# A change to a kernel

A Trainium2 kernel in raw Bass. Each change is traced through the code before it is run; then its result is given, and at the end why.

## The inputs

From the reference program:

~~~python
D_MODEL = 1024
BATCH = 1
SEQ = 256
DEPTH = 2
GRID_W = 64
CTX_LEN = 256
CHUNK = 64
GLA_HEADS = 4
GLA_DK = 64
GLA_DV = 128
GLA_GATE_RANK = 16
GLA_GATE_TAU = 16.0
ATT_Q_HEADS = 8
ATT_KV_HEADS = 2
ATT_HEAD_DIM = 64
ATT_GROUP = ATT_Q_HEADS // ATT_KV_HEADS
ROPE_AXIS_DIM = ATT_HEAD_DIM // 2
ROPE_THETA = 10000.0
Q_BLOCK = 128
HGRN_HEADS = 8
HGRN_DF = 128
HGRN_DV = D_MODEL // HGRN_HEADS
D_FF = ((8 * D_MODEL + 3 * 256 - 1) // (3 * 256)) * 256
EVEN_SIZES = (GLA_HEADS * GLA_DK, GLA_HEADS * GLA_DK, GLA_HEADS * GLA_DV, GLA_HEADS * GLA_DV, 2 * GLA_GATE_RANK,
              ATT_Q_HEADS * ATT_HEAD_DIM, ATT_KV_HEADS * ATT_HEAD_DIM, ATT_KV_HEADS * ATT_HEAD_DIM)
ODD_SIZES = (HGRN_HEADS * HGRN_DF,) * 3 + (HGRN_HEADS * HGRN_DV,) * 2
EVEN_MIX = GLA_HEADS * GLA_DV + ATT_Q_HEADS * ATT_HEAD_DIM
ODD_MIX = HGRN_HEADS * HGRN_DV
N_EVEN = (DEPTH + 1) // 2
N_ODD = DEPTH // 2
EPS = 1e-6
ADA_CHUNKS = 6
H_A = 8
Q_LORA = 256
KV_LORA = 128
NOPE_DIM = 64
def setup_inputs(seed=0):
    out = dict(first_inputs(seed))
    for name, value in second_inputs(seed + 1).items():
        if name != "x":
            out[name + "_2"] = value
    return out
def setup_inputs(seed=0):
    import zlib
    import numpy as np
    out = dict(_drawn_inputs(seed))
    spreads = {}
    factors = {'norm_post_mix': 3.748,
     'norm_pre_ffn': 3.39,
     'norm_post_ffn': 4.23,
     'gla_b_gate': 8.0,
     'gla_out_norm': 5.585,
     'att_q_norm': 8.0,
     'att_k_norm': 8.0,
     'hgrn_lower_bounds': 8.0,
     'hgrn_out_norm': 6.597,
     'norm1_g_2': 8.0,
     'norm2_g_2': 6.705,
     'mla_q_norm_g_2': 8.0,
     'mla_w_uq_2': 4.082,
     'mla_kv_norm_g_2': 8.0,
     'mla_qn_g_2': 8.0,
     'mla_kn_g_2': 8.0,
     's5_a_re_f_2': 64.0,
     's5_a_im_f_2': 59.496,
     's5_b_re_f_2': 64.0,
     's5_b_im_f_2': 64.0,
     's5_c_re_f_2': 64.0,
     's5_c_im_f_2': 64.0,
     's5_log_dt_f_2': 64.0,
     's5_a_re_b_2': 64.0,
     's5_a_im_b_2': 59.832,
     's5_b_re_b_2': 64.0,
     's5_b_im_b_2': 64.0,
     's5_c_re_b_2': 64.0,
     's5_c_im_b_2': 64.0,
     's5_log_dt_b_2': 64.0}
    for name, (base, spread) in spreads.items():
        noise = np.random.default_rng([zlib.crc32(name.encode()), seed]).standard_normal(out[name].shape)
        drawn = base * np.exp(spread * noise) if base else spread * noise
        out[name] = jnp.asarray(drawn.astype(out[name].dtype))
    for name, factor in factors.items():
        out[name] = (out[name] * factor).astype(out[name].dtype)
    return out
~~~

## The kernel

This version passes the check below. Parts that the changes do not touch are left out, as marked.

~~~python
from contextlib import ExitStack
import itertools
import math
import numpy as np
import concourse.bass as bass
from concourse import mybir
F32 = mybir.dt.float32
F32R = mybir.dt.float32r
U8 = mybir.dt.uint8
ALU = mybir.AluOpType
ACT = mybir.ActivationFunctionType
AX = mybir.AxisListType
D = 1024
KT = 8
T = 512
TC = 256
# ... lines 17 to 22 left out
    at = 0
# ... lines 24 to 39 left out
    at = 0
# ... lines 41 to 47 left out
    early, at = at, stay
# ... lines 49 to 53 left out
NSTAY, NEARLY, NLATE = _cst_layout()
NCST = NSTAY + 3200
# ... lines 56 to 59 left out
    def then_inc(self, sem, step):
        return self
BLANK = Blank()
class Events:
    def __init__(self, nc, ctx):
        self.nc, self.ctx = nc, ctx
        self.sems, self.n, self.at, self.bank, self.ends = {}, {}, {}, {}, {}
# ... lines 67 to 71 left out
    def up(self, name, key, step):
# ... lines 73 to 79 left out
class Engine:
    def __init__(self, p, name, e, core=None, stage="start"):
        self.p, self.E, self.name, self.e, self.stage = p, p.E, name, e, stage
        self.core = {"seen": {}, "table": None, "turn": {}, "free": {}, "frees": {}} if core is None else core
        self.kind = stage.split(".")[-1]
        self.own = None
    def on(self, stage):
        return type(self)(self.p, self.name, self.e, self.core, stage)
    def sig(self, *key, bank=None):
        name = f"{self.kind}_{self.name}"
        n = self.E.up(name, (self.stage,) + key if key else None, 1)
        self.own = (name, n)
        if self.E.counting:
            self.E.ends[self.stage, self.name] = (name, n)
        if bank is not None:
            self.E.bank[(self.stage,) + key] = bank
        return self.E.sem(name), 1
    def wait_ge(self, *key, of=None):
        key = (of or self.stage,) + key if key else None
        if key is None:
            if self.own is not None:
                self._wait(*self.own)
            return None
        if key in self.E.at or not self.E.counting:
            self._wait(*self.E.at[key])
        return self.p.ps[self.E.bank[key]] if key in self.E.bank else None
# ... lines 106 to 110 left out
    def fence(self, *stages):
        for (stage, _), (name, n) in list(self.E.ends.items()):
            if stage in stages and not self.E.counting:
                self._wait(name, n)
        self.core["free"], self.core["turn"] = {}, {}
    def clear(self):
        self.core["free"], self.core["turn"] = {}, {}
class Pe(Engine):
    def mm(self, out, w, x, start, stop):
        if self.e is None:
            return BLANK
        return self.e.matmul(out, w, x, start=start, stop=stop, skip_group_check=True)
# ... lines 123 to 126 left out
    def tr(self, out, a):
        if self.e is None:
            return BLANK
        return self.e.transpose(out, a, self.p.c("ident"))
# ... lines 131 to 141 left out
class Vec(Engine):
    def tt(self, out, a, b, op):
        return BLANK if self.e is None else self.e.tensor_tensor(out, a, b, op)
    def mul(self, out, a, b):
        return self.tt(out, a, b, ALU.mult)
# ... lines 147 to 150 left out
    def ts(self, out, a, s1, op0, s2=None, op1=None):
        if self.e is None:
            return BLANK
        return self.e.tensor_scalar(out, a, s1, None, op0) if op1 is None else self.e.tensor_scalar(out, a, s1, s2, op0, op1)
    def stt(self, out, a, s, b, op0, op1):
        return BLANK if self.e is None else self.e.scalar_tensor_tensor(out=out, in0=a, scalar=s, in1=b, op0=op0, op1=op1)
# ... lines 157 to 164 left out
    def scan(self, out, a, b, op=ALU.add):
# ... lines 166 to 175 left out
    def act(self, out, a, func, scale=1.0, bias=0.0, accum=None):
        self.table(func)
        if self.e is None:
            return BLANK
        if accum is None:
            return self.e.activation(out, a, func, bias=bias, scale=scale)
        return self.e.activation(out, a, func, bias=bias, scale=scale, accum_out=accum)
    def copy(self, out, a, scale=None):
        if self.e is None:
            return BLANK
        return self.e.activation(out, a, ACT.Copy) if scale is None else self.e.activation(out, a, ACT.Copy, scale=scale)
# ... lines 187 to 215 left out
        self.X = sb("X", [128, KT, T])
        self.H = sb("H", [128, KT, T])
# ... lines 218 to 221 left out
        self.RS = sb("RS", [128, T])
# ... lines 223 to 234 left out
        self.PS = ctx.enter_context(nc.psum_tensor("ps", [128, 8, 512], F32))
        self.ps = [self.PS[:, i, :] for i in range(8)]
# ... lines 237 to 240 left out
    def v(self, name, i=0, n=1):
        a, _ = VEC[name]
        return self.vec[:, a + i:a + i + n]
    def c(self, name, n=None, p0=0, p1=128):
        a, w = CST[name]
        return self.cst[p0:p1, a:a + (w if n is None else n)]
# ... lines 247 to 266 left out
    def __init__(self, room, at=0, end=None):
        self.room, self.at, self.end = room, at, end
# ... lines 269 to 287 left out
    def act(self, act):
        act = act.on(self.name)
        act.wait_ge("vec")
        act.act(self.e, self.src, ACT.Exp, scale=-1.0).then_inc(*act.sig("exp"))
# ... lines 292 to 306 left out
class Mods:
    def __init__(self, p, n, W, bias, blk, l, pre, post, pre2, post2, pause, bufs, more_bufs=None, kn=2):
# ... lines 309 to 311 left out
        self.bias = VEC[bias][0] + 48 * l
        self.M, self.CO = p.MM[n % 2], p.COS[n % 2]
        self.loads = 3 * self.nq
        self.at = [bufs[g % len(bufs)] if g < 4 or more_bufs is None else more_bufs[g % len(more_bufs)] for g in range(self.loads)]
# ... lines 316 to 331 left out
    def wait_co(self, e, j):
        e.wait_ge("co", of=self.name(self.rows[j][0]))
# ... lines 334 to 371 left out
    def act(self, act, parts=(0, 1, 2)):
        for r in parts:
            for _ in range((self.nq - 1) * (1 + self.pause) + 1):
                yield
            self.copy_act(act, r)
            for _ in range(self.pause):
                yield
            yield
            yield
            yield
    def cols_dve(self, dve, r):
        p, M, e = self.p, self.M, dve.on(self.name(r))
        e.wait_ge("turned")
# ... lines 385 to 390 left out
        for j, (part, idx, name, one) in enumerate(self.rows):
# ... lines 392 to 406 left out
class Norm:
    def __init__(self, p, stage, n0, j, shift, mods, x=None, context=None, two=False):
        self.p, self.stage, self.n0, self.j, self.shift, self.mods = p, stage, n0, j, shift, mods
        self.x, self.bank = x, 6 if x is None else 0 if x[0] != "odd.res" else 3
        self.context, self.two = context, two
        self.s0 = n0 if context is None else TC
        self.first = p.room(11264, T)
    def coeffs(self, t, w):
        return self.mods.CO[:, self.j, w, t:t + 1], self.mods.M[:, 8 * self.shift + t, w:w + 1]
    def pe(self, pe):
        p, a = self.p, self.s0
        pe.vacant(self.bank)
        for t in range(1, KT, 2) if self.two else range(KT):
            pe.wait_ge("two" if self.two else "sq", t)
# ... lines 421 to 424 left out
    def pool(self, pool):
        if self.two:
            for t in range(1, KT, 2):
                pool.wait_ge("sq", t)
                a, b = self.p.H[:, t - 1, self.n0:T], self.p.H[:, t, self.n0:T]
                pool.add(a, a, b).then_inc(*pool.sig("two", t))
    def context_act(self, act):
        p, act = self.p, act.on(self.stage)
        act.wait_ge(*self.context[1:], of=self.context[0])
        for t in range(KT):
            act.act(p.H[:, t, 0:TC], p.X[:, t, 0:TC], ACT.Square).then_inc(*act.sig("csq", t))
# ... lines 436 to 442 left out
    def context_root(self, act, ps):
        p, act = self.p, act.on(self.stage)
        act.wait_ge("csum")
        act.act(p.RS[:, 0:TC], ps[:, TC:T], ACT.Ln, scale=1.0 / D, bias=p.eps()).then_inc(*act.sig("clnsum"))
        act.wait_ge("clnsum")
        act.act(p.RS[:, 0:TC], p.RS[:, 0:TC], ACT.Exp, scale=-0.5).then_inc(*act.sig("crstd"))
    def head_act(self, act, meanwhile=None):
        p, a, rs = self.p, self.s0, self.p.RS[:, self.s0 - self.n0:T - self.n0]
        for t in range(KT):
            if self.x is not None:
                act.wait_ge(*self.x[1:], t, of=self.x[0])
            act.act(p.H[:, t, a:T], p.X[:, t, a:T], ACT.Square).then_inc(*act.sig("sq", t))
# ... lines 455 to 457 left out
        act.act(rs, p.ps[self.bank][:, 0:T - a], ACT.Ln, scale=1.0 / D, bias=p.eps()).then_inc(*act.sig("lnsum"))
        act.wait_ge()
        act.act(rs, rs, ACT.Exp, scale=-0.5).then_inc(*act.sig("rstd"))
    def act_shift(self, act, t):
        p, n0 = self.p, self.n0
        act.wait_ge("xn", t)
        for w, a, b in halves(n0):
            sc, sh = self.coeffs(t, w)
            i = act.act(p.H[:, t, a:b], p.H[:, t, a:b], ACT.Identity, scale=sc, bias=sh)
        i.then_inc(*act.sig("h", t))
# ... lines 468 to 478 left out
    def dve_one(self, dve, t):
        p, n0, n = self.p, self.n0, T - self.n0
        dve.mul(p.H[:, t, n0:T], p.X[:, t, n0:T], p.RS[:, 0:n]).then_inc(*dve.sig("xn", t))
    def dve_shift(self, dve, t):
        p, n0 = self.p, self.n0
        self.mods.wait_co(dve, self.j)
        dve.wait_ge("xn", t)
        for w, a, b in halves(n0):
            sc, sh = self.coeffs(t, w)
            i = dve.ts(p.H[:, t, a:b], p.H[:, t, a:b], sc, ALU.mult, sh, ALU.add)
        i.then_inc(*dve.sig("h", t))
# ... lines 490 to 493 left out
    def act_part(self, act, k):
        p, n0, n = self.p, self.n0, T - self.n0
        act.wait_ge("h", k)
        act.copy(p.HP[:, 0, k, 0:n], p.H[:, k, n0:T]).then_inc(*act.sig("hi", k))
    def dve_part(self, dve, k):
# ... lines 499 to 501 left out
        dve.sub(p.HP[:, 1, k, 0:n], p.H[:, k, n0:T], p.HP[:, 0, k, 0:n].bitcast(F32)).then_inc(*dve.sig("hp", k))
    def flow_act(self, act, pieces):
# ... lines 504 to 506 left out
        for t in range(KT):
            if t == 0:
                act.wait_ge("xn", 0)
                for w, a, b in halves(self.n0):
                    sc, sh = self.coeffs(0, w)
# ... lines 512 to 519 left out
    def flow_dve(self, dve, pieces):
# ... lines 521 to 523 left out
        for t in range(KT):
            if t == 0:
                dve.mul(self.first[:, 0:T - n0], p.X[:, 0, n0:T], p.RS[:, 0:T - n0]).then_inc(*dve.sig("xn", 0))
                self.mods.wait_co(dve, self.j)
                dve.wait_ge("xn", 0)
                for w, a, b in halves(n0):
                    sc, sh = self.coeffs(0, w)
                    i = dve.ts(p.H[:, 0, a:b], self.first[:, a - n0:b - n0], sc, ALU.mult, sh, ALU.add)
                i.then_inc(*dve.sig("h", 0))
                continue
            self.dve_one(dve, t)
            if t % 2 == 0:
                self.dve_shift(dve, t)
            if t:
                self.dve_part(dve, t - 1)
            if t == 2:
                pieces.norm_dve(dve, 1)
# ... lines 541 to 546 stand in the diff
        self.groups = ((0, 1), (2, 3), (4, 5), (6, 7)) if down.add else ((0, 1, 2, 3, 4, 5), (6, 7))
        self.bank = 0 if down.banks is None else 4
        self.late = 6 if n0 == 0 else 8
        self.context = None
    def pe(self, pe):
# ... lines 552 to 556 left out
        for g, group in enumerate(self.groups):
            pe.wait_ge("added", group[-1])
            i = pe.mm(p.ps[self.bank][:, 0:n], p.c("ones"), self.sq[:, group[0], 0:n], g == 0, g == len(self.groups) - 1)
# ... lines 560 to 569 left out
    def gate_act(self, act, t):
# ... lines 571 to 573 left out
        y, Y = self.src_of(t), self.down.Y
# ... lines 575 to 578 left out
    def gate_dve(self, dve, t):
        self.mods.wait_co(dve, self.j)
        dve.wait_ge("sq", t)
        y, Y = self.src_of(t), self.down.Y
# ... lines 583 to 586 left out
    def act(self, act):
        p, n0, n, act = self.p, self.n0, T - self.n0, act.on(self.name)
        for t in range(KT):
            if self.down.add:
                act.wait_ge("y", t)
            else:
                act.wait_ge("sum", self.down.c, t, of=self.src)
            act.act(self.sq[:, t, 0:n], self.src_of(t), ACT.Square).then_inc(*act.sig("sq", t))
        for t in range(4, self.late):
            self.gate_act(act, t)
        act.wait_ge("sumsq")
        rs = p.RS[:, n0:T]
        act.act(rs, p.ps[self.bank][:, 0:n], ACT.Ln, scale=1.0 / D, bias=p.eps()).then_inc(*act.sig("lnsum"))
        act.wait_ge("lnsum")
        act.act(rs, rs, ACT.Exp, scale=-0.5).then_inc(*act.sig("rstd"))
        for t in range(self.late, KT):
            self.gate_act(act, t)
        if self.context is not None:
            self.context.context_root(act, p.ps[self.bank])
# ... lines 606 to 613 left out
    def block(self, e, t):
        p, n0, Y = self.p, self.n0, self.down.Y
        e.wait_ge("rstd")
        e.wait_ge("gated", t)
        e.mul(Y[:, t, :], Y[:, t, :], p.RS[:, n0:T]).then_inc(*e.sig("yn", t))
        e.wait_ge("yn", t)
        e.add(p.X[:, t, n0:T], p.X[:, t, n0:T], Y[:, t, :]).then_inc(*e.sig("x", t))
    def dve(self, dve):
        n, Y, dve = T - self.n0, self.down.Y, dve.on(self.name)
# ... lines 623 to 625 left out
        for t in range(KT):
            if self.down.add:
                ps = dve.wait_ge("sum", self.down.c, t, of=self.src)[:, 0:n]
                dve.add(Y[:, t, :], ps, Y[:, t, :]).then_inc(*dve.sig("y", t))
# ... lines 630 to 637 left out
class Pieces:
# ... lines 639 to 657 left out
    def act_part(self, act, x):
        if x < len(self.list):
# ... lines 660 to 663 left out
            elif self.prior is not None:
                act.wait_ge("used", max(y for y in range(len(self.prior.list)) if y % 4 == x), of=self.prior.name)
# ... lines 666 to 703 left out
def out_loads(W, order):
    def load(ks):
        part = lambda i: lambda s: s[:, 1024 * i:1024 * i + 1024]
# ... lines 707 to 762 left out
        for a, (kind, c0, m, at, _) in enumerate(blocks):
# ... lines 764 to 812 left out
        b, ps = e.take()
# ... lines 814 to 817 left out
    def act(self, e):
        u = self.u
        ps = e.wait_ge("out", u, 0)
        for g in range(2):
            for h in range(2):
                i = e.copy(self.keys[64 * h:64 * h + 64, g, :], ps[64 * g:64 * g + 64, :])
        i.then_inc(*e.sig("taken", u, 0))
        ps = e.wait_ge("out", u, 1)
        e.copy(self.wide, ps[:, :]).then_inc(*e.sig("taken", u, 1))
        ps = e.wait_ge("out", u, 2)
        e.copy(self.z, ps[:, :]).then_inc(*e.sig("taken", u, 2))
    def turned_act(self, e):
        ps = e.wait_ge("turned")
        e.copy(self.values.rearrange("p j x -> p (j x)"), ps[:, :]).then_inc(*e.sig("values"))
class Down:
    def __init__(self, p, c, kt, n, x, bufs, Y, add=False, last=False, resid=None, banks=None):
        self.p, self.c, self.kt, self.n, self.x, self.bufs, self.Y, self.add, self.last, self.resid = p, c, kt, n, x, bufs, Y, add, last, resid
# ... lines 835 to 839 left out
    def row_pe(self, pe, k, y, ts=tuple(range(KT))):
# ... lines 841 to 878 left out
    def act(self, act, ahead, ready, beside=()):
        beside = iter(beside)
        for k in range(self.kt):
            next(ahead)
            self.act_part(act, k + 3, ready)
            next(beside, None)
        self.end_act(act)
# ... lines 886 to 917 left out
class OutProj:
    def __init__(self, p, n, W, MIX, n0, norm, mods, order, ready, prior=None, free=None, banks=None):
# ... lines 920 to 940 left out
    def row_pe(self, pe, k):
        ts = tuple(range(KT)) if k or self.down.banks else (3, 4, 5, 0, 1, 2, 6, 7)
# ... lines 943 to 948 left out
    def act(self, act, x0, k0):
        for k in range(KT):
            self.some_act(act, [k] if k >= x0 else [], [k] if k >= k0 else [])
        self.down.end_act(act.on(self.name))
        if self.resid:
            self.resid.act(act)
# ... lines 955 to 960 left out
class Swiglu:
    def __init__(self, p, l, n0, x, mods, prep=None):
        self.p, self.name, self.x, self.n0, self.n, self.prep = p, f"ffn{l}.up", x, n0, T - n0, prep
# ... lines 964 to 970 left out
        Y = p.H[:, :, n0:T]
# ... lines 972 to 981 left out
        self.norm = Norm(p, self.name, n0, 2, 3, mods, x)
# ... lines 983 to 1006 left out
    def act(self, act):
        n, e = self.n, act.on(self.name)
        self.norm.flow_act(e, self.pieces)
        ahead = self.pieces.act_ahead(e)
        for c, (a, b) in enumerate(self.parts):
            ready = lambda e, k, a=a: e.wait_ge("taken", (a + k) // 2, 2 * (k % 2) + 1)
            for g in range(a // 2, b // 2):
                for _ in range(4):
                    next(ahead)
                if g == b // 2 - 1:
                    self.downs[c].begin_act(e, ready)
                for m in range(2):
                    ps = e.wait_ge("out", g, 2 * m)
                    if g:
                        e.wait_ge("taken", g - 1, 2 * m + 1)
                    e.act(self.tmp[m], ps[:, 0:n], ACT.Silu).then_inc(*e.sig("taken", g, 2 * m))
            self.downs[c].act(e, ahead, ready, self.end_act(act) if self.down.c == c else ())
        self.resid.act(act)
# ... lines 1025 to 1054 left out
    def __init__(self, p, l, n0, x, mods, prep=None):
        self.p, self.name, self.x, self.n0, self.n, self.prep = p, f"mlp{l}.up", x, n0, T - n0, prep
# ... lines 1057 to 1070 left out
        self.norm = Norm(p, self.name, n0, 2, 3, mods, x, two=n0 == 0)
# ... lines 1072 to 1090 left out
    def act(self, act):
        n, e = self.n, act.on(self.name)
        self.norm.flow_act(e, self.pieces)
        ahead = self.pieces.act_ahead(e)
        for c, (a, b) in enumerate(self.parts):
            ready = lambda e, k, a=a: e.wait_ge("squared", a + k)
            for g in range(a // 4, b // 4):
                for _ in range(4):
                    next(ahead)
                if g == b // 4 - 1:
                    self.downs[c].begin_act(e, ready)
                if c and g == a // 4:
                    e.wait_ge("xp", c - 1, self.downs[c - 1].kt - 1)
                for m in range(4):
                    ps = e.wait_ge("out", g, m)
                    e.act(self.G[:, 4 * g + m - a, :], ps[:, 0:n], ACT.Relu).then_inc(*e.sig("taken", g, m))
            self.downs[c].act(e, ahead, ready)
# ... lines 1108 to 1131 left out
    def __init__(self, p, name, loads, mods, outs, x=None, context=None):
        self.p, self.name, self.outs, self.early = p, name, outs, x is None
        self.pieces = Pieces(p, name, loads)
        self.norm = Norm(p, name, 0, 0, 0, mods, x, context)
# ... lines 1136 to 1153 left out
    def act(self, e):
        if self.early:
            self.norm.mods.wait_co(e, self.norm.j)
            for t in range(KT):
                if t % 2 == 1:
                    self.norm.act_shift(e, t)
                if t in self.FIRST:
                    self.pieces.act_part(e, self.FIRST.index(t))
                self.norm.act_part(e, t)
        else:
            self.norm.flow_act(e, self.pieces)
        ahead = self.pieces.act_ahead(e)
        small = None
        for u, (kind, outs) in enumerate(self.outs):
            for _ in range(4):
                next(ahead)
            if kind == "small":
                small = outs
                small.act(e)
                continue
            if small is not None and u == small.u + 1:
                small.turned_act(e)
            for a, out in enumerate(outs):
                ps = e.wait_ge("out", u, a)
                if kind == "narrow":
                    rows, _, m, at, dst = out
                    i = e.copy(dst, ps[:, 0:m] if rows == "tokens" else ps[at:m, :])
                else:
                    dst, func, scale = out
                    i = e.act(dst, ps[:, :], func, scale=scale)
                i.then_inc(*e.sig("taken", u, a))
# ... lines 1185 to 1202 left out
class Levels:
    def __init__(self, p, tag, before, q, ks, F, c0, nc, scale, heads, bufs, lo, hi, ready):
        self.p, self.tag, self.before, self.q, self.ks, self.F, self.c0, self.nc = p, tag, before, q, ks, F, c0, nc
        self.scale, self.heads, self.bufs, self.lo, self.hi, self.ready = scale, heads, bufs, lo, hi, ready
# ... lines 1207 to 1219 left out
    def products_pe(self, pe, m):
        nc, tag = self.nc, self.tag
        E, U, V = self.bufs[m % 2]
# ... lines 1223 to 1241 left out
    def decay_act(self, act, n):
        E = self.bufs[n % 2][0]
        act.wait_ge("split", self.tag, n)
        act.act(E, E, ACT.Exp, scale=self.scale).then_inc(*act.sig("E", self.tag, n))
    def act(self, act):
        for n in range(self.N + 2):
            if n < self.N:
                self.decay_act(act, n)
            yield
    def keys_pool(self, pool, m):
        tag, nc, c0, nz = self.tag, self.nc, self.c0, self.N
        E, U, V = self.bufs[m % 2]
# ... lines 1254 to 1287 left out
    def split_dve(self, dve, n):
        tag, nc, c0, nz = self.tag, self.nc, self.c0, self.N
        L = LEVELS[n]
        E = self.bufs[n % 2][0]
# ... lines 1292 to 1297 left out
        F = self.F
        both = lambda x, step, w: bass.AP(x.tensor, x.offset, [list(x.ap[0]), [step, 2], [2 * L, 64 * nc // L], w])
# ... lines 1300 to 1304 left out
    def queries_dve(self, dve, m):
        E, U, V = self.bufs[m % 2]
# ... lines 1307 to 1328 left out
class Across:
    def __init__(self, p, tag, before, q, ks, F, q0, nq, scale, W, Q, heads, chunks, lo, hi):
        self.p, self.tag, self.before, self.q, self.ks, self.F, self.q0, self.nq = p, tag, before, q, ks, F, q0, nq
        self.scale, self.W, self.Q, self.heads, self.chunks, self.lo, self.hi = scale, W, Q, heads, chunks, lo, hi
# ... lines 1333 to 1375 left out
    def groups(self, h):
        pb, sz = self.heads[h][0:2]
        K = lambda s, j: self.W[s][pb:pb + sz, 128 * j:128 * j + 128]
        X = lambda s, j: self.W[2 + s][pb:pb + sz, j, :]
# ... lines 1380 to 1389 left out
        for a, part in enumerate(self.groups(h)):
# ... lines 1391 to 1399 left out
        for a, part in enumerate(self.groups(h)):
# ... lines 1401 to 1406 left out
class Folded(Levels):
# ... lines 1408 to 1417 left out
        b, ps = pe.take(self.lo, self.hi)
# ... lines 1419 to 1428 left out
        b, ps = pe.take(self.lo, self.hi)
# ... lines 1430 to 1434 left out
    def decay_act(self, act, n):
        E = self.buf(n)
        act.wait_ge("split", self.tag, n)
        act.act(E, E, ACT.Exp).then_inc(*act.sig("E", self.tag, n))
    def split_dve(self, dve, n):
        tag, nc, c0 = self.tag, self.nc, self.c0
        L, E, F, K = LEVELS[n], self.buf(n), self.F, self.K
# ... lines 1442 to 1445 left out
        both = lambda x, step, w: bass.AP(x.tensor, x.offset, [list(x.ap[0]), [step, 2], [2 * L, 64 * nc // L], w])
# ... lines 1447 to 1452 left out
    def queries_dve(self, dve, m):
        E = self.buf(m)
# ... lines 1455 to 1493 left out
        b, ps = pe.take(self.lo, self.hi) if self.hi else (self.lo, self.p.ps[self.lo])
# ... lines 1495 to 1497 left out
    def act(self, act, *key):
        self.square(act, *key)
        self.root(act)
    def square(self, act, *key):
        ps = act.wait_ge(*key)
# ... lines 1503 to 1505 left out
        ps = act.wait_ge("osum", self.tag)
        act.act(r, ps[:, self.sums], ACT.Ln, scale=1.0 / 128, bias=self.p.eps()).then_inc(*act.sig("oln", self.tag))
        act.wait_ge()
        act.act(r, r, ACT.Exp, scale=-0.5).then_inc(*act.sig("or", self.tag))
    def dve(self, dve, *key):
        ps = dve.wait_ge(*key)
# ... lines 1512 to 1522 left out
        b, ps = pe.take(self.lo, self.hi)
# ... lines 1524 to 1529 left out
        ps = act.wait_ge("hsum", self.tag)
# ... lines 1531 to 1533 left out
    def act(self, act):
        self.square(act)
        self.root(act)
# ... lines 1537 to 1545 left out
        b, ps = pe.take(self.lo, self.hi)
# ... lines 1547 to 1550 left out
        ps = dve.wait_ge("rot", self.tag)
# ... lines 1552 to 1558 left out
        self.p, self.tag, self.units, self.scale, self.st = p, tag, units, scale, st
# ... lines 1560 to 1656 left out
class Even:
    LAG = 4
    def __init__(self, p, mods, next_mods, before, params):
        self.p, self.mods, self.more, self.before, self.params = p, mods, next_mods, before, params
        io = p.io
        W = io["even_w_in"][0]
# ... lines 1663 to 1685 left out
        self.F = [low(2, 4, 128) for _ in range(2)]
# ... lines 1687 to 1705 left out
        spare = Place(lambda at, *shape: shaped(p.cst, at, NCST, shape), NEARLY)
# ... lines 1707 to 1904 left out
    def act(self, act):
        e = act.on("even.in")
        e.fence(*self.before)
        self.proj.act(e)
        act.fence("even.in")
        g, a, A = act.on("even.gla"), act.on("even.att"), self.attend
        for s in range(self.steps):
            t, t1, t2, n, n1 = self.unit(s), self.unit(s - 1), self.unit(s - 2), self.item(s), self.item(s - 1)
            mods, r, k = self.late_mods(s)
            if k == 3:
                mods.copy_act(act, r)
            if n is not None:
                self.square_act(a, n)
            if n1 is not None:
                self.root_act(a, n1)
            self.gates_act(g, s)
            if t1 is not None:
                A.copy_one(a, t1, 0)
            if t is not None:
                A.exps(a, t)
            if t2 is not None:
                A.gather(a, t2)
            if self.halving(s):
                m, h = self.halving(s)
                self.levels[m].decay_act(g, h)
            self.linear_act(g, s)
            if t1 is not None:
                A.copy_one(a, t1, 1)
            if s >= self.steps - 3:
                self.out.some_act(act, *self.EARLY[s - self.steps + 3])
        self.out.act(act, 3, 5)
# ... lines 1936 to 1978 left out
class Odd:
    def __init__(self, p, mods, next_mods, before):
        self.p, self.mods, self.more, self.before = p, mods, next_mods, before
        W = self.W = p.io["odd_w_in"][0]
        self.norm = Norm(p, "odd.in", 0, 0, 0, mods, ("ffn0.res", "x"))
# ... lines 1984 to 2112 left out
        e, S = act.on("odd.proj"), self.sets[h % 2]
# ... lines 2114 to 2137 left out
        p, e, S = self.p, dve.on("odd.proj"), self.sets[h % 2]
# ... lines 2139 to 2172 left out
        b, ps = e.take(6, 7)
# ... lines 2174 to 2220 left out
    def pe(self, pe):
# ... lines 2222 to 2226 left out
        more = self.more.pe(pe)
# ... lines 2228 to 2236 left out
    def act(self, act):
        e = act.on("odd.in")
        self.norm.flow_act(e, self.pieces)
        ahead = self.pieces.act_ahead(e)
        for u in range(2):
            for _ in range(4):
                next(ahead)
            for a in range(4):
                ps = e.wait_ge("out", u, a)
                e.copy(self.V[:, 4 * u:4 * u + 4, a, :], ps[:, :].rearrange("p (h x) -> p h x", h=4)).then_inc(*e.sig("taken", u, a))
        e.wait_ge("lbmax")
        e.act(self.ex, self.ex, ACT.Exp).then_inc(*e.sig("lbexp"))
        more = self.more.act(act)
        together(self.pieces_act(ahead), self.project_act(act, 0))
        for h in range(8):
            together(*([self.pieces_act(ahead)] if h < 7 else []), self.out_act(act, h), self.mix_act(act, h),
                     self.cross_act(act, h), self.read_act(act, h - 1), *([self.project_act(act, h + 1)] if h < 7 else []), steps(more, 11))
        together(self.read_act(act, 7), more)
        self.out.act(act, 10, 7)
    def dve(self, dve):
# ... lines 2257 to 2262 left out
        more = self.more.dve(dve)
# ... lines 2264 to 2271 left out
class Mla:
    LAG = 5
    def __init__(self, p, mods, next_mods, before):
        self.p, self.mods, self.more, self.before = p, mods, next_mods, before
        io = p.io
        W = io["w_in_2"][0]
# ... lines 2278 to 2317 left out
        self.F, self.Rv = p.H[:, 7, :], p.H[:, 3, :]
# ... lines 2319 to 2708 left out
    def act(self, act):
        e = act.on("params.prep")
        e.wait_ge("ldt")
        e.act(self.dt, self.ldt[:, 2], ACT.Exp).then_inc(*e.sig("dt"))
        e.wait_ge("re")
        e.act(self.mag, self.re, ACT.Exp).then_inc(*e.sig("mag"))
        e.act(self.out[:, :, 512:544], self.re, ACT.Exp, scale=4.0).then_inc(*e.sig("r4"))
        e.wait_ge("th")
        e.act(self.s, self.th, ACT.Sin).then_inc(*e.sig("sin"))
        e.act(self.x, self.th, ACT.Abs).then_inc(*e.sig("abs"))
        e.wait_ge("quarter")
        e.act(self.c, self.x, ACT.Sin).then_inc(*e.sig("cos"))
# ... lines 2721 to 2805 left out
class S5Prepare:
# ... lines 2807 to 2837 left out
    def load_half(self, e, fh, n):
        src = self.p.io["s5m"][self.d][2 * n:2 * n + 2, :, 16 * fh:16 * fh + 16, :]
        e.dma(self.src.rearrange("p (i q x) -> p i q x", i=2, q=16), src.rearrange("i p q x -> p i q x")).then_inc(*e.full("full_prep", "src", fh, n))
    def load_tables(self, e, fh):
        u = 2 * self.d + fh
        C, A = self.params.tabC, self.params.tabA
        e.dma(self.C.rearrange("p i q n -> p i (q n)"), C[:, :, 256 * u:256 * u + 256]).then_inc(*e.full("full_tabc", "C", fh))
        e.dma(self.A.rearrange("p i q n -> p i (q n)"), A[:, :, 128 * u:128 * u + 128]).then_inc(*e.full("full_taba", "A", fh))
    def store(self, e, fh, what, n):
# ... lines 2847 to 2853 left out
        e.wait_ge("block", fh, what)
        e.dma(to, self.out[n % 2].rearrange("p (i n) -> p i n", i=2)).then_inc(*e.full(f"full_out{n % 2}", "stored", n))
    def transfers(self, e):
        at = self.ends()[0]
        yield 0
        e.wait_ge("stored", of="params.prep")
# ... lines 2860 to 2886 left out
    def work(self, e):
# ... lines 2888 to 2892 left out
        for fh in range(2):
            for what in self.ORDER:
# ... lines 2895 to 2900 left out
                if kind == "W":
                    e.wait_ge("src", fh, 0)
                    todo = cmul(e, [fj(half(out, i)) for i in range(2)], self.pw(64 * (3 - k), fh), src, t)
                elif kind == "P":
                    e.wait_ge("C", fh)
                    e.wait_ge("A", fh)
# ... lines 2907 to 2910 left out
                elif k == 0:
                    e.wait_ge("src", fh, 1)
# ... lines 2913 to 2920 left out
                e.E.at[e.stage, "block", fh, what] = e.own
                n += 1
                yield
    def conjugate(self, e, out):
        im = self.src[:, 512:1024]
        e.wait_ge()
        e.ts(im, im, -1.0, ALU.mult).then_inc(*e.sig())
        e.wait_ge()
        e.copy(out, self.src).then_inc(*e.sig())
        yield
# ... lines 2931 to 2940 stand in the diff
        self.LWflat = [p.slots[3][:, 0:2048], spare(2048)]
        cst = spare(1024)
# ... lines 2943 to 2948 stand in the diff
        self.V = [place(2, 2048) for _ in range(2)]
        self.T1, self.T2 = place(2048), place(2048)
        self.r4 = p.RW[:, 0:64].rearrange("p (d q) -> p d q", d=2)
        last = place(1024)
        self.W, self.W3 = p.slots[0][:, 0:3072], [cst, p.slots[0][:, 3072:4096], last]
        self.Pf = [p.slots[1 + i] for i in range(2)]
        self.LW = [z.rearrange("p (f t x) -> p f t x", f=4, t=4) for z in self.LWflat]
        self.Y = p.slots[3][:, 2048:4096].rearrange("p (f n) -> p f n", f=8)
# ... lines 2957 to 2960 left out
        self.pieces = Pieces(p, "s5.glu", [self.glu_load(g) for g in range(4)], (1, 2, 0, 3))
        self.pieces.free = self.place_free
        self.then = None
    def glu_load(self, g):
        W = self.p.io["s5_w_glu_2"][0]
        view = lambda h: lambda s: s[:, 2048 * h:2048 * h + 2048].rearrange("p (k n) -> p k n", k=KT)
        return 4096, [(view(h), W[:, c:c + 256].rearrange("(k p) n -> p k n", p=128)) for h, c in ((0, D + 256 * g), (1, 256 * g))]
    def place_free(self, e, x):
        e.wait_ge("y", 2, 3, of="s5.scan")
        e.wait_ge("bu", 3, 3, 1, of="s5.scan")
# ... lines 2971 to 2977 left out
    def Wt(self, u, s, i, f):
        buf, at = (self.W3[u % 3], 0) if s == 3 else (self.W, 1024 * s)
        return buf[:, at + 512 * i + 128 * f:at + 512 * i + 128 * f + 128]
    def sp(self, sp):
# ... lines 2982 to 2984 left out
        def load_W(u):
            if u == 0:
                e.slot_free(0)
            else:
                e.wait_ge("turned", u - 1, 2, 1)
            e.dma(self.W, params.W[u][:, 0:3072]).then_inc(*e.full("full_slot0", "W", u))
            if u == 3:
                e.wait_ge("turned", 0, 3, 1)
# ... lines 2993 to 3004 left out
        def load_last_CA():
            e.wait_ge("turned", 3, 2, 1)
# ... lines 3007 to 3025 left out
        for s, key in enumerate((("y", 3, 3), ("scanned", 2), ("scanned", 3))):
            e.slot_until(s, ("s5.scan", key))
        e.slot_until(3, ("s5.glu", ("g", 7)))
        self.pieces.sp(sp.on("s5.glu"))
    def turn_pe(self, e, u):
        e.wait_ge("W", u)
        for i in range(2):
            for s in range(4):
                if s == 3:
# ... lines 3035 to 3041 stand in the diff
        if u:
            e.wait_ge("bu", u - 1, 3, 1)
        for i in range(2):
            for s in range(4):
                ps = e.wait_ge("turned", u, s, i)
                e.copy(self.Wb[:, :, s, i, :], ps[:, :].rearrange("p (f x) -> p f x", f=4)).then_inc(*e.sig("Wb", u, s, i))
                yield
    def inputs_pe(self, e, u):
        d, fh = divmod(u, 2)
        U = self.p.H
        for i in range(2):
            e.wait_ge("Wb", u, 3, i)
            bs = [e.take(4 * i, 4 * i + 4) for j in range(4)]
            for f in range(4):
# ... lines 3056 to 3067 stand in the diff
                            m.then_inc(*e.sig("bu", u, j, i, bank=b))
                            e.until(b, "V", u, j, i)
    def inputs_act(self, e, u):
# ... lines 3071 to 3076 left out
    def scan_dve(self, e, u):
        d, fh = divmod(u, 2)
# ... lines 3079 to 3094 left out
        e.copy(v3(Vi), self.r4[:, d, 16 * fh:16 * fh + 16].unsqueeze(2).broadcast_to([128, 16, 128])).then_inc(*e.sig())
# ... lines 3096 to 3099 left out
        e.scan(Vr, Vi, T1).then_inc(*e.sig())
        e.wait_ge()
        e.scan(T1, Vi, T2).then_inc(*e.sig())
# ... lines 3103 to 3111 left out
    def response_pe(self, e, u):
        fh = u % 2
        e.wait_ge("CA", u)
        e.wait_ge("W3", u)
        for f in range(4):
            b, ps = e.take(0, 4)
# ... lines 3118 to 3128 stand in the diff
        if u >= 2:
            e.wait_ge("y", u - 2, 3)
        else:
            e.wait_ge("LW0", u)
        for f in range(4):
            ps = e.wait_ge("resp", u, f)
            for j in range(4):
                js = slice(32 * j, 32 * j + 32)
                i = e.copy(self.LW[u % 2][js, f, :, js], ps[js, 0:128].rearrange("p (t x) -> p t x", x=32))
            i.then_inc(*e.sig("LW", u, f))
    def outputs_pe(self, e, u):
        d, fh = divmod(u, 2)
        U = self.p.H
        for k in range(KT):
            e.wait_ge("h", k, of="s5.in")
        XX = [self.v3(self.V[u % 2][:, 1, :]), self.v3(self.V[u % 2][:, 0, :])]
        outs = []
# ... lines 3146 to 3153 stand in the diff
            for tau in range(1 - d, 4):
                e.mm(o[:, tau:4, :], self.LW[u % 2][:, f, tau, :], lat[:, 0:4 - tau, :], tau == 1 - d, False)
        e.wait_ge("scanned", u)
        for f, (b, o) in enumerate(outs):
            for s in range(4):
                for i in range(2):
                    for j in range(4):
                        q = 4 * j + f
                        m = e.mm(o[32 * j:32 * j + 32, s, :], self.CA[u // 3][i][s + 1][:, j, f, :], XX[i][:, q, 63:127], False, s == 3 and i == 1)
            m.then_inc(*e.sig("y", u, f, bank=b))
            e.until(b, "Y", u, f)
    def collect_act(self, e, u):
        if u == 2:
            e.wait_ge("y", 2, 3)
        for f in range(4):
            o = e.wait_ge("y", u, f)[:, 0:256]
            if u == 2:
                e.copy(self.Y2[:, f, :], o).then_inc(*e.sig("Y", u, f))
# ... lines 3172 to 3189 stand in the diff
            if u == 3:
                e.E.at[e.stage, "all", F] = e.E.at[e.stage, "Y", u, f]
    def pe(self, pe):
        p, e = self.p, pe.on("s5.in")
        self.norm.pe(e)
        self.turn_pe(pe.on("s5.scan"), 0)
        e = pe.on("s5.scan")
        for step in self.ORDER:
            what, u = step.split()
            if what == "turn":
                self.turn_pe(e, int(u))
            elif what == "inputs":
                self.inputs_pe(e, int(u))
            elif what == "response":
# ... lines 3204 to 3225 left out
    def act(self, act):
# ... lines 3227 to 3235 left out
        for step in self.ORDER:
            what, u = step.split()
# ... lines 3238 to 3247 left out
        for f in range(8):
            e.wait_ge("all", f, of="s5.scan")
            e.act(self.G[:, f, :], self.Y[:, f, :], ACT.Gelu_apprx_tanh).then_inc(*e.sig("g", f))
# ... lines 3251 to 3266 left out
    def dve(self, dve):
        p, e = self.p, dve.on("s5.scan")
        e.fence("1.prep")
        for u in range(2):
            e.fill(self.LWflat[u]).then_inc(*e.sig("LW0", u))
        self.norm.dve(dve.on("s5.in"))
        g = dve.on("s5.glu")
        for step in self.ORDER:
# ... lines 3275 to 3282 stand in the diff
                for k in range(4):
                    self.glu_dve(g, k)
                self.pieces.dve_part(g, 0)
# ... lines 3286 to 3291 left out
        for g in range(4):
            for y in range(4 * g, 4 * g + 4):
                self.pieces.dve_part(e, y + 3)
            for x in (2 * g, 2 * g + 1):
                ps = e.wait_ge("za", x)
                e.wait_ge("sg", x)
                e.mul(self.O[:, x, :], ps[:, 0:TC], self.sgm[x % 2]).then_inc(*e.sig("o", x))
                e.wait_ge("o", x)
                X = p.X[:, x, TC:T]
# ... lines 3301 to 3306 stand in the diff
    def __init__(self, p, mods, even, params):
        self.start, self.mods, self.norm, self.params = Start(p), mods, even.proj.norm, params
    def sp(self, sp):
# ... lines 3310 to 3314 left out
    def pe(self, pe):
        self.start.pe(pe)
        self.norm.pe(pe.on(self.norm.stage))
        together(self.mods.pe(pe, (0,)))
    def act(self, act):
        self.start.act(act)
        self.params.act(act)
        act.on(Start.name).wait_ge("x")
        self.norm.head_act(act.on(self.norm.stage))
        together(self.mods.act(act, (0,)))
# ... lines 3325 to 3332 left out
class Last:
    def __init__(self, p, before):
        self.p, self.before = p, before
    def sp(self, sp):
        e = sp.on("end.store")
        for a in range(0, KT, 2):
            e.wait_ge("y", 0, a + 1, of=self.before)
            e.dma(self.p.io["outX"][:, a:a + 2], self.p.X[:, a:a + 2, TC:T]).then_inc(*e.full("stored", "out", a))
# ... lines 3341 to 3465 left out
def program(nc, p):
# ... lines 3467 to 3487 left out
    _, _, ffn0, odd, ffn1, mla, mlp0, s5, mlp1 = stages
# ... lines 3489 to 3533 left out
~~~

## The check

Each version is built for the chip and then run in the instruction-level simulator with its race detector on. The run must end, and the outputs must be finite and agree with the reference within bounds. A version can fail by a data race, a semaphore race, a deadlock, NaN or inf, wrong values, a read of memory that it has not written, or a refusal by the build. The simulator fills memory that was never written with NaN and refuses most reads of bytes that still belong to an earlier tile.

## Change 1, to the kernel above

~~~diff
--- before.py
+++ after.py
@@ -541,6 +541,31 @@
             if t == 4:
                 pieces.norm_dve(dve, 2)
         self.dve_part(dve, KT - 1)
+class ByFour(Norm):
+    @staticmethod
+    def turned(x):
+        return x.rearrange("p (n s) -> p s n", s=4)
+    def part(self, t, w):
+        return self.p.H[:, t, :].rearrange("p (s g n) -> p s g n", s=4, g=2)[:, :, 1 - w]
+    def dve_one(self, dve, t):
+        p = self.p
+        h = p.H[:, t, :].rearrange("p (s n) -> p s n", s=4)
+        dve.mul(h, self.turned(p.X[:, t, :]), self.turned(p.RS[:, :])).then_inc(*dve.sig("xn", t))
+    def act_shift(self, act, t):
+        act.wait_ge("xn", t)
+        for w in range(2):
+            sc, sh = self.coeffs(t, w)
+            h = self.part(t, w)
+            i = act.act(h, h, ACT.Identity, scale=sc, bias=sh)
+        i.then_inc(*act.sig("h", t))
+    def dve_shift(self, dve, t):
+        self.mods.wait_co(dve, self.j)
+        dve.wait_ge("xn", t)
+        for w in range(2):
+            sc, sh = self.coeffs(t, w)
+            h = self.part(t, w)
+            i = dve.ts(h, h, sc, ALU.mult, sh, ALU.add)
+        i.then_inc(*dve.sig("h", t))
 class Resid:
     def __init__(self, p, name, down, src, n0, j, mods, sq):
         self.p, self.name, self.down, self.src, self.n0, self.j, self.mods, self.sq = p, name, down, src, n0, j, mods, sq
@@ -2931,10 +2956,10 @@
 class S5:
     ORDER = ("inputs 0", "response 0", "turn 1", "inputs 1", "turn 2", "scan 0", "outputs 0", "collect 0",
              "inputs 2", "response 1", "turn 3", "scan 1", "outputs 1", "collect 1", "inputs 3", "response 2", "response 3", "scan 2",
-             "outputs 2", "collect 2", "skip 3", "scan 3", "add 2", "outputs 3", "collect 3")
+             "outputs 2", "collect 2", "scan 3", "add 2", "outputs 3", "collect 3")
     def __init__(self, p, mods, before, params):
         self.p, self.mods, self.before, self.params = p, mods, before, params
-        self.norm = Norm(p, "s5.in", 0, 0, 0, mods, ("mlp0.up", "y", 1), two=True)
+        self.norm = ByFour(p, "s5.in", 0, 0, 0, mods, ("mlp0.up", "y", 1), two=True)
         spare = Place(lambda at, *shape: shaped(p.cst, at, NCST, shape), 256)
         place = Place(p.room)
         self.CAflat = place(5120)
@@ -2943,6 +2968,7 @@
         one, four = (lambda z, k=k: z.rearrange("p (k j f x) -> p k j f x", k=k, j=4, f=4) for k in (1, 4))
         self.CA4 = [[self.CAflat[:, 2560 * i:2560 * i + 2048] for i in range(2)], [p.slots[0][:, 2048 * i:2048 * i + 2048] for i in range(2)]]
         self.CA1 = [[self.CAflat[:, 2560 * i + 2048:2560 * i + 2560] for i in range(2)], [spare(512), p.RS[:, :]]]
+        self.skip = spare(8, 32)
         self.CA = [[[four(a)[:, k] for k in range(4)] + [one(b)[:, 0]] for a, b in zip(*two)] for two in zip(self.CA4, self.CA1)]
         self.CAv = [[four(a) for a in two] for two in self.CA4]
         self.Wb = place(4, 4, 2, 128)
@@ -3035,7 +3061,7 @@
                     e.wait_ge("W3", u)
                 b, ps = e.take(*(0, 4) if u else (4, 8))
                 for f in range(4):
-                    m = e.mm(ps[:, 128 * f:128 * f + 128], self.Wt(u, s, i, f), self.p.c("ident"), True, True)
+                    m = e.tr(ps[:, 128 * f:128 * f + 128], self.Wt(u, s, i, f))
                 m.then_inc(*e.sig("turned", u, s, i, bank=b))
                 e.until(b, "Wb", u, s, i)
     def turn_act(self, e, u):
@@ -3056,12 +3082,11 @@
                 e.wait_ge("h", 4 * fh + f, of="s5.in")
                 for s in range(4):
                     for j, (b, ps) in enumerate(bs):
-                        v = U[32 * j:32 * j + 32, 4 * fh + f, :]
+                        r = s if d == 0 else 3 - s
+                        v = U[32 * j:32 * j + 32, 4 * fh + f, 128 * r:128 * r + 128]
                         o = ps[:, 128 * f:128 * f + 128]
-                        if d == 0:
-                            v = v.rearrange("p (n s) -> p n s", s=4)[:, :, s]
-                        else:
-                            v = v.rearrange("p (g n) -> p g n", g=2)[:, :, 255 - s::-4]
+                        if d == 1:
+                            v = v.rearrange("p (g n) -> p g n", g=2)[:, :, ::-1]
                             o = o.rearrange("p (g n) -> p g n", g=2)
                         m = e.mm(o, self.Wb[32 * j:32 * j + 32, f, s, i, :], v, s == 0, s == 3)
                         if f == 3 and s == 3:
@@ -3118,11 +3143,12 @@
             for i in range(2):
                 for j in range(4):
                     m = e.mm(ps[32 * j:32 * j + 32, 0:128].rearrange("p (t x) -> p t x", x=32), self.Wt(u, 3, i, f)[:, 32 * j:32 * j + 32],
-                             self.CAv[u // 3][i][:, :, j, f, :], i == 0, i == 1 and u < 2)
-            if u >= 2:
-                for j in range(4):
-                    js = slice(32 * j, 32 * j + 32)
-                    m = e.mm(ps[js, 0:32], self.p.c("ident")[js, js], self.LW[u % 2][js, f, 0, js], False, True)
+                             self.CAv[u // 3][i][:, :, j, f, :], i == 0, False)
+            for j in range(4):
+                js = slice(32 * j, 32 * j + 32)
+                e.wait_ge("skip", j)
+                more = self.skip[js, 4 * fh + f, :] if u < 2 else self.LW[u % 2][js, f, 0, js]
+                m = e.mm(ps[js, 0:32], self.p.c("ident")[js, js], more, False, True)
             m.then_inc(*e.sig("resp", u, f, bank=b))
             e.until(b, "LW", u, f)
     def response_act(self, e, u):
@@ -3146,8 +3172,8 @@
         for f in range(4):
             F = 4 * fh + f
             b, ps = e.take(4, 8)
-            lat = U[:, F, TC:T] if d == 0 else U[:, F, T - 1:TC - 1:-1]
-            lat = lat.rearrange("p (n s) -> p s n", s=4)
+            lat = U[:, F, :].rearrange("p (s n) -> p s n", s=4)
+            lat = lat[:, :, 64:128] if d == 0 else lat[:, ::-1, 127:63:-1]
             o = ps[:, 0:256].rearrange("p (s n) -> p s n", s=4)
             outs.append((b, o))
             e.wait_ge("LW", u, f)
@@ -3172,18 +3198,21 @@
             else:
                 yf = self.Y[:, 4 * u + f, :]
                 e.copy(yf.rearrange("p (n s) -> p s n", s=4), o.rearrange("p (s n) -> p s n", s=4)).then_inc(*e.sig("Y", u, f))
-    def skip_dve(self, e):
-        for f in range(8):
-            e.wait_ge("Y", f // 4, f % 4)
-            e.wait_ge("h", f, of="s5.in")
-            e.stt(self.Y[:, f, :], self.p.H[:, f, TC:T], self.p.v("s5d", f), self.Y[:, f, :], ALU.mult, ALU.add).then_inc(*e.sig("skip", f))
+    def skip_pool(self, e):
+        e.wait_ge("squared", 31, of="mlp0.up")
+        for j in range(4):
+            js = slice(32 * j, 32 * j + 32)
+            e.wait_ge()
+            one = self.p.c("ident")[js, js].unsqueeze(1).broadcast_to([32, 8, 32])
+            d = self.p.v("s5d", 0, 8)[js].unsqueeze(2).broadcast_to([32, 8, 32])
+            e.mul(self.skip[js], one, d).then_inc(*e.sig("skip", j))
     def collect_dve(self, e, u):
         for f in range(4):
             F = 4 * (u - 2) + f
             o = self.Y2[:, f, :] if u == 2 else e.wait_ge("y", u, f)[:, 0:256]
             if u == 2:
                 e.wait_ge("Y", u, f)
-            e.wait_ge("skip", F)
+            e.wait_ge("Y", F // 4, F % 4)
             yv = self.Y[:, F, 255::-1].rearrange("p (n s) -> p s n", s=4)
             i = e.add(yv, o.rearrange("p (s n) -> p s n", s=4), yv)
             i.then_inc(*e.sig("all", F) if u == 2 else e.sig("Y", u, f))
@@ -3275,8 +3304,6 @@
             what, u = step.split()
             if what == "scan":
                 self.scan_dve(e, int(u))
-            elif what == "skip":
-                self.skip_dve(e)
             elif what == "add" or what == "collect" and int(u) == 3:
                 self.collect_dve(e, int(u))
             if what == "add":
@@ -3301,6 +3328,10 @@
                 e.stt(X, self.O[:, x, :], self.mods.CO[:, 1, 0, x:x + 1], X, ALU.mult, ALU.add).then_inc(*e.sig("x", x))
         self.then.dve_first(dve)
     def pool(self, pool):
+        e = pool.on("s5.scan")
+        e.fence("1.prep")
+        self.skip_pool(e)
+        e.wait_ge()
         self.norm.pool(pool.on("s5.in"))
         pool.on("s5.in").fence(*self.before)
 class First:
~~~

### Trace

1. The diff, hunk by hunk.
- Hunk 1 adds `ByFour(Norm)`: `dve_one` writes `H[:, t, :]` in (s n) order from X and RS; both shifts work on `part(t, w)`. Signals "xn", "h".
- Hunk 2 drops "skip 3" from ORDER and makes the "s5.in" norm a `ByFour`.
- Hunk 3 adds `self.skip = spare(8, 32)` in `p.cst`.
- Hunk 4 replaces `e.mm(ps, Wt, ident, True, True)` by `e.tr(ps, Wt)`.
- Hunk 5 re-indexes `U` in `inputs_pe`.
- Hunk 6 gives every u four extra matmuls in `response_pe`, waiting on "skip".
- Hunk 7 re-indexes `lat` in `outputs_pe`.
- Hunk 8 removes `skip_dve`, adds `skip_pool`, and makes `collect_dve` wait on "Y".
- Hunk 9 removes the "skip" branch on DVE.
- Hunk 10 puts a fence, `skip_pool` and an own wait ahead of `norm.pool`.

2. The new layout of H. `turned` maps token 4n+s to (s, n), and `h` stores it at column 128s+n. Token 0 goes to column 0, token 5 to column 129, token 511 to column 511. RS is turned alike, so each token meets its own rstd. The squares held in H earlier are overwritten over the same full range as before. `S5.dve` calls `self.norm.dve`, and `norm.dve` is left out. `flow_dve`, whose t == 0 branch writes in token order, is not the call printed here.

3. Which half gets which coefficient? `part` splits n as (g, n'), n = 64g + n'. g = 0 holds tokens 0..255 and g = 1 holds tokens 256..511. `part(t, w)` takes g = 1 − w, so w = 0 is tokens TC:T. `halves` is left out. The printed line `X = p.X[:, x, TC:T]` with `CO[:, 1, 0, x:x + 1]` pairs w = 0 with TC:T, which agrees. On DVE the two `ts` calls touch disjoint columns and follow `wait_ge("xn", t)`. The signal is on the second call, as in the base class.

4. `inputs_pe`. For d = 0 the old operand was token 4n+s. The new one is columns 128s..128s+127, again token 4n+s. For d = 1 the old operand in group g ran 255−s, 251−s, …, that is 256g + 255 − s − 4k. The new one has r = 3−s and n = 64g + 63 − k, so the token is 4(64g+63−k) + 3 − s = 256g + 255 − s − 4k. For s = 0, g = 0, k = 0 both give 255; for s = 3, g = 1, k = 63 both give 256. The shape [32, 2, 64] is unchanged, and the step goes from −4 to −1.

5. `outputs_pe`. For d = 0 the old `lat[s, n]` was 256 + 4n + s; the new `[:, :, 64:128]` gives 4(64+n) + s, identical. For d = 1 the old value was 511 − 4n − s; the new takes s' = 3−s and n' = 127−n, giving 508 − 4n + 3 − s, identical. `127:63:-1` has 64 elements. The later `lat[:, 0:4 - tau, :]` slices a reversed axis; for tau = 3 it keeps s' = 3 only, in range.

6. Is the skip term the same number? The old code added `H * s5d` to the latent Y once per F. Now tap 0 of `LW` gains diag(d) for u < 2, since `skip[p, F, x] = ident[p, x] * s5d[p, F]` within each 32-block and `4 * fh + f` covers F = 0..7 over u = 0, 1. The printed loop `range(1 - d, 4)` skips tau = 0 for d = 0, so does the term get lost? For u ≥ 2 the last matmul adds `LW[u % 2][js, f, 0, js]`, the tap 0 left by u − 2, into the response. With d = 1 the loop starts at tau = 0 and applies it: `o[s] += LW0.T @ lat[s]`, the same token. The diagonal thus enters once, through u = 2 and 3, and `collect_dve` adds it back reversed.

7. PSUM flags in `response_pe`. For each j the i = 0 matmul starts on partitions 32j..32j+31. The Trainium skill, "PSUM — Partial Sum Buffer", states that a first matmul clears the written-bits only on the quadrants it writes, so the four groups are independent. Each sets columns 0:128, and the new matmul adds on columns 0:32 of the same quadrant. Its operands start at partition 32j and its output at 32j, so the tile position (32j, 32j) matches. The same page warns about different row tiles writing one bank × quadrant. The four new matmuls write four different quadrants. The warning as worded covers row tiles of one tiling mode; the preceding matmuls use all 128 rows, and this sequence was already issued for u ≥ 2. The page states that matmuls complete in program order, so the "resp" signal on j = 3 covers all.

8. Who writes `skip` before its first read? `skip_pool` writes all 128 × 256 elements in four multiplies, each signalling ("skip", j) in stage "s5.scan". PE waits `e.wait_ge("skip", j)` in the same stage before reading rows js. Operands are SBUF only, legal for GpSimd, and start at 0, 32, 64, 96. The multiplies write disjoint partitions, and each waits on its predecessor.

9. Are the bytes under `skip` free? The printed `spare` calls give 256 + 2048 + 1024 + 512 = 3840 columns, and `skip` takes 3840..4095, 1 KiB per partition. The bound is NSTAY + 3200, so NSTAY must reach 896; `_cst_layout` is left out and the total cannot be formed. Earlier users of these columns are left out too. The write is guarded by `e.fence("1.prep")`, the fence DVE takes before filling the spare `LWflat[1]`, and by ("squared", 31) of "mlp0.up", the last of 32 squares. Whether these cover every earlier reader of columns 3840..4095 is not printed.

10. The transpose. `lhsT.T @ ident` is the transpose of `Wt`, so the value is the same, fp32 in and out. Each call clears the bank's bits but not its data, and the four blocks never accumulate. Signal and `until` are unchanged.

11. Waits lost with `skip_dve`. It waited on ("Y", f // 4, f % 4) and ("h", f). `collect_dve` now waits on ("Y", F // 4, F % 4): F = 0 gives ("Y", 0, 0), F = 7 gives ("Y", 1, 3), the ACT copies that write `Y[:, F]`. It does not read H. The DVE read of H is gone, so no later writer of H needs it. One write per `Y[:, F]` remains on DVE.

12. A cycle of waits? Pool waits on "1.prep" and "mlp0.up", both earlier than "s5.in". Neither is shown to need later Pool work. `norm.pool` is only delayed, and "response 0" comes after the norm on PE. The closing `e.wait_ge()` waits on Pool's own last signal.

13. Weighing. Indices, coefficients, the skip term and the waits all close on printed lines. The open points are the room in `p.cst` and its earlier readers, both left out. The riskiest new access is Pool's write of `self.skip` and PE's read of it. `e.fence("1.prep")` and the "squared" wait guard the write as far as printed, and `e.wait_ge("skip", j)` closes the read. The version is expected to pass.

Verdict before the run: it passes the check (chance of passing: 71 in 100).

### Result

The version passed the check. It also gave the right result on a Trainium2 chip.

## Why change 1 passed

A near version failed with a data race:

~~~text
RaceCondition: Serialization hazard (Pool instruction with Q7 core 0 reading SBUF partitions 96-111 then Pool instruction with Q7 core 6 reading SBUF partitions 96-111): the earlier instruction is Pool instruction #143 and engine Pool is only synchronized with Pool instructions through #142 when the current instruction issues; two Q7 cores both reading, or both writing, the same 16 SBUF partitions at the same time can corrupt data and hang the Pool engine (seen on trn2 hardware). Make the Pool engine wait for the earlier instruction's completion before it issues the current one.
Earlier instruction:
[cut]
~~~

From that version to this one:

~~~diff
--- before.py
+++ after.py
@@ -3332,4 +3332,5 @@
         e.fence("1.prep")
         self.skip_pool(e)
+        e.wait_ge()
         self.norm.pool(pool.on("s5.in"))
         pool.on("s5.in").fence(*self.before)
~~~

The weakest place is the hand-over on Pool from the last multiply of `skip_pool` to the first `pool.add` of `Norm.pool`. The multiply for j = 3 covers partitions 96..127 only, while the add covers all 128. The add waits only on ACT's "sq", and `pool.on("s5.in")` starts with `own = None`. The `e.wait_ge()` after `self.skip_pool(e)` is what holds Pool until ("skip", 3) completes.

The near version lacks that line. Its message reports core 0, then core 6, reading partitions 96-111, with Pool synchronized through #142 but not #143. The pair is cut; it is likely the j = 3 multiply, which had waited on j = 2, and the first add.

The deciding rule comes from the message: two Q7 cores must not read, or write, the same 16 partitions at once. The Trainium skill, "GPSIMD Engine Reference", says consecutive Pool instructions are no barrier between cores.

The adds in `Norm.pool` print no such wait between them. They all span 128 partitions, so each core likely keeps its own. The near version on a chip: not run.

The trace in hindsight. The pass was forecast without seeing its tightest point. Steps 4 to 8 carried it, and their indices recount correctly. Step 12 noted the closing `e.wait_ge()` only under deadlock and never compared the j = 3 multiply with the next `pool.add`; step 13 named `skip` as riskiest instead.

Step 1 is false in "gives every u four extra matmuls": u = 2, 3 already had them; they are new for u = 0, 1, four per f, 16 per u.

Steps 2, 3 and 9 rested on left-out lines (`norm.dve`, `halves`, `_cst_layout`). Step 13 is therefore false in "all close on printed lines": the coefficients rest on `halves`, and the call of the new `dve_one` rests on `norm.dve`. Step 10's "clears the bank's bits" guessed the flags of an fp32 transpose. The results settle the room, the earlier readers and the values; the chip run showed no wrong value from step 7's row tiles.

To carry over. When a change adds a Pool instruction on a partition slice such as 96..127, check the next Pool instruction: if both read, or both write, those partitions and it does so from another start partition, a wait that covers the earlier one's completion or an explicit drain must stand between them, even when both only read.
